# A change to a kernel

A Trainium2 kernel in raw Bass. Each change is traced through the code before it is run; then its result is given, and at the end why.

## The inputs

From the reference program:

~~~python
D_MODEL = 1024
BATCH = 1
SEQ = 512
DEPTH = 2
DEC_BATCH = 8
DEC_SEQ = 8
PAST_LEN = 256
PAGE_SIZE = 128
D_MIX = D_MODEL
D_A = D_MIX // 2
H_A = 8
DH_A = D_A // H_A
CHUNK = 128
D_B = D_MIX - D_A
H_B = 4
DV = D_B // H_B
DK = DV // 2
D_QK = H_B * 2 * DK
D_IN = 2 * D_A + 2 * D_QK + D_B
Q_BLOCK = 128
ATTN_SCALE = DK ** -0.5
NEG_INF = -1e30
N_GROUPS = 4
E_PER = 4
N_EXP = N_GROUPS * E_PER
TOP_K = 2
D_E = 256
EPS = 1e-6
kernel_name = "hymba_chunkmlp_diffattn_hmoe_step"
_drawn_inputs = setup_inputs
def setup_inputs(seed: int = 0) -> dict:
    key = jax.random.key(seed)
    ks = jax.random.split(key, 26)
    n_pages = PAST_LEN // PAGE_SIZE
    n_used = DEC_BATCH * n_pages
    n_pool = n_used + n_used // 4
    f = jnp.float32
    nrm = lambda k, shape, s: jax.random.normal(k, shape, f) * s
    gain = lambda k, shape: 1.0 + 0.02 * jax.random.normal(k, shape, f)
    page_table = jax.random.permutation(ks[4], n_pool)[:n_used].reshape(DEC_BATCH, n_pages).astype(jnp.int32)
    return {
        "x_prompt": nrm(ks[0], (BATCH, SEQ, D_MODEL), 1.0),
        "x_sample": nrm(ks[1], (DEC_BATCH, DEC_SEQ, D_MODEL), 1.0),
        "cache_k": nrm(ks[2], (DEPTH, n_pool, PAGE_SIZE, H_B, 2 * DK), 1.0),
        "cache_v": nrm(ks[3], (DEPTH, n_pool, PAGE_SIZE, H_B, DV), 1.0),
        "page_table": page_table,
        "norm1_g": gain(ks[5], (DEPTH, D_MODEL)),
        "w_in": nrm(ks[6], (DEPTH, D_MODEL, D_IN), D_MODEL ** -0.5),
        "a_vnorm_g": gain(ks[7], (DEPTH, D_A)),
        "a_ws": nrm(ks[8], (DEPTH, H_A, CHUNK, CHUNK), CHUNK ** -0.5),
        "a_bs": 1.0 + nrm(ks[9], (DEPTH, H_A, CHUNK), 0.02),
        "qn_g": gain(ks[10], (DEPTH, DK)),
        "kn_g": gain(ks[11], (DEPTH, DK)),
        "lam_q1": nrm(ks[12], (DEPTH, DK), 0.1),
        "lam_k1": nrm(ks[13], (DEPTH, DK), 0.1),
        "lam_q2": nrm(ks[14], (DEPTH, DK), 0.1),
        "lam_k2": nrm(ks[15], (DEPTH, DK), 0.1),
        "b_onorm_g": gain(ks[16], (DEPTH, DV)),
        "w_out": nrm(ks[17], (DEPTH, D_MIX, D_MODEL), D_MIX ** -0.5),
        "norm2_g": gain(ks[18], (DEPTH, D_MODEL)),
        "router_g": nrm(ks[19], (DEPTH, D_MODEL, N_GROUPS), D_MODEL ** -0.5),
        "router_e": nrm(ks[20], (DEPTH, D_MODEL, N_EXP), D_MODEL ** -0.5),
        "w_gate": nrm(ks[21], (DEPTH, N_EXP, D_MODEL, D_E), D_MODEL ** -0.5),
        "w_up": nrm(ks[22], (DEPTH, N_EXP, D_MODEL, D_E), D_MODEL ** -0.5),
        "w_down": nrm(ks[23], (DEPTH, N_EXP, D_E, D_MODEL), D_E ** -0.5),
    }
def setup_inputs(seed=0):
    import zlib
    import numpy as np
    out = dict(_drawn_inputs(seed))
    spreads = {}
    factors = {'a_vnorm_g': 8.108, 'a_bs': 9.624, 'b_onorm_g': 2.966, 'norm2_g': 4.162}
    for name, (base, spread) in spreads.items():
        noise = np.random.default_rng([zlib.crc32(name.encode()), seed]).standard_normal(out[name].shape)
        drawn = base * np.exp(spread * noise) if base else spread * noise
        out[name] = __import__('jax').numpy.asarray(drawn.astype(out[name].dtype))
    for name, factor in factors.items():
        out[name] = (out[name] * factor).astype(out[name].dtype)
    return out
~~~

## The kernel

This version passes the check below. Parts that the changes do not touch are left out, as marked.

~~~python
import math
from contextlib import ExitStack, contextmanager
import numpy as np
import concourse.bass as bass
from concourse import mybir
ALU = mybir.AluOpType
ACT = mybir.ActivationFunctionType
AX = mybir.AxisListType
F32 = mybir.dt.float32
BF16 = mybir.dt.bfloat16
P = 128
L = 2
D = 1024
KD = D // P
NT = 5
TP = 4
TOK = NT * P
NB, NS = 8, 8
NROW = NB * NS
H = 4
DK, DV = 64, 128
HA, DHA = 8, 64
PAGES = 2
NPOOL = 20
E, G, EG = 16, 4, 4
# ... lines 26 to 28 left out
W = 512
# ... lines 30 to 37 left out
EXTRA = 2 * (TP * P + NROW) // P - 1
# ... lines 39 to 49 left out
NPAR = _at
# ... lines 51 to 55 left out
C_SLOTS = slice(8 * P + NT * 4, 8 * P + NT * 4 + 24)
# ... lines 57 to 60 left out
NC16 = 4 * P + NB * NROW
# ... lines 62 to 64 left out
    def __init__(self, sem, name, totals, start=0, answers=None):
        self.sem, self.name, self.totals = sem, name, totals
# ... lines 67 to 69 left out
    def step(self, loop):
        if self.answers:
            return self.answers.step(loop)
        return self.totals.get((self.name, loop), 0)
    def inc(self, *label, by=1):
        self.local += by
        self.where[label] = (self.local, tuple(n for n, _, _ in Count.loops))
        return self.sem, by
# ... lines 78 to 84 left out
    def at(self, *label, less=0):
        local, names = (self.answers or self).where.get(label, (1 + less, ()))
        return self.sem, self.value(local - less + (self.begin if self.answers else 0), names)
    def now(self, more=0):
        return self.value(self.local + more, [n for n, _, _ in Count.loops])
TURNS = {"layer": L, "extra": EXTRA // 2}
def only_if(eng, cond, body, arrivals=(), uncounted=()):
    before = {c: c.local for c in Count.every}
    with eng.If(cond):
        body()
    after = {c: c.local for c in Count.every}
    with eng.Else():
        for c in before:
            c.local = before[c]
        if not arrivals:
            eng.drain()
        for c in before:
            if after[c] != before[c] and c not in uncounted:
                if c in arrivals:
                    eng.wait_ge(c.sem, c.now())
                eng.sem_inc(c.sem, after[c] - before[c])
                c.local = after[c]
    eng.nop()
@contextmanager
def turns(eng, name):
    before = {c: c.local for c in Count.every}
# ... lines 111 to 118 left out
def program(nc, totals, d):
    Count.loops, Count.every = [], []
    with ExitStack() as ctx:
        def sb(name, shape, dt=F32):
            return ctx.enter_context(nc.sbuf_tensor(name, shape, dt))
        def count(name, start=0, answers=None):
            return Count(ctx.enter_context(nc.semaphore(name)), name, totals, start, answers)
        h_rows = nc.dram_tensor("h_rows", [TOK, D], F32).ap()
        y_rows = nc.dram_tensor("y_rows", [2 * TOK, D], F32).ap()
        x = sb("x", [P, NT, D])
        ring = sb("ring", [P, RING, PIECE])
        hT_cols = sb("hT", [P, KD * TOK])
# ... lines 131 to 134 left out
        es = spare[:, 3072:3072 + 640].rearrange("p (b k) -> p b k", b=2)
        aTs = spare[:, 3712:3712 + 384].rearrange("p (b j k) -> p b j k", b=2, j=3)
        cat_cols = sb("cat", [P, KD * TOK])
# ... lines 138 to 143 left out
        qk = sb("qk", [P, 2 * H * TOK])
        qT, kT = (qk[:, i * H * TOK:(i + 1) * H * TOK].rearrange("p (h t) -> p h t", h=H) for i in range(2))
        hn2 = qk[:, :].rearrange("p (t n) -> p t n", t=NT)
        par = sb("par", [P, NPAR])
        ws = sb("ws", [P, HA, P])
        kc = sb("kc", [P, 2, H, PAGES * P])
        vc = sb("vc", [P, 2, PAGES, W])
        sqj = sb("sqj", [P, 2, W])
        tmp = sb("tmp", [P, W])
        o_sb = sb("o_sb", [P, 2, W])
        oT = sb("oT", [P, H, P])
        c32 = sb("c32", [P, NC32])
        c16 = sb("c16", [P, NC16], BF16)
# ... lines 157 to 161 left out
        act_sb = cat_cols[:, 1536:2048].rearrange("p (b f) -> p b f", b=2)
        actT = cat_cols[:, 2048:2560].rearrange("p (b f t) -> p b f t", b=2, f=2)
# ... lines 164 to 177 stand in the diff
        half = sb("half", [P, 64])
        pages = sb("pages", [1, NB * PAGES], mybir.dt.int32)
        ps = ctx.enter_context(nc.psum_tensor("ps", [P, 8, 512], F32))
        stat = {}
# ... lines 182 to 191 left out
        full = {u: count(f"full_{u}") for u in FIRST}
        read = {u: count(f"read_{u}", 1, full[u]) for u in FIRST}
        def bank(u, k=0):
# ... lines 195 to 201 stand in the diff
        pages_in = count("pages_in")
        k_stored, va_stored, v_stored, stored = count("k_stored"), count("va_stored"), count("v_stored"), count("stored")
        act_s, dve_s, pool_s = count("act_s"), count("dve_s"), count("pool_s")
        dve_c, pool_c = count("dve_c"), count("pool_c")
        pool_passed = ctx.enter_context(nc.semaphore("pool_passed"))
        x_ready = count("x_ready", NT)
        h_stored = count("h_stored")
        hs_in = [count(f"hs_in{b}") for b in range(2)]
        hs_used = [count(f"hs_used{b}", 1) for b in range(2)]
# ... lines 211 to 222 stand in the diff
        for n in range(E):
# ... lines 224 to 236 left out
        OT = {t: spare_turn(4 * t + 9) if t < TP - 1 else f"T{t % 2}" for t in range(NT)}
        SO_AT = {g: spare_turn(n) for n, works in SMALL.items() for name, g in works if name == "so"}
        PT_AT = {g: spare_turn(n) for n, works in SMALL.items() for name, g in works if name == "pT"}
        def extra_slots(eng, name):
            eng.wait_ge(*dve_s.at("flags"))
            eng.sem_inc(passed[name], 1)
            return eng.value_load(flags[0:1, 0:1], min_val=0, max_val=EXTRA)
        @block.sync
# ... lines 245 to 258 stand in the diff
                    sp.dma_start(ring[:, SLOT[i], :], d["w"][bass.DynSlice(l * W_LAYER + PIECE_AT[i], 1), :, :].rearrange("a p n -> (a p) n")
# ... lines 260 to 266 stand in the diff
                                i = W_LAYER + b * PER_EXPERT + j
                                sp.wait_ge(piece_used.sem, l * PER_LAYER + q * (2 * PER_EXPERT) + (i - RING + 1 + CREDIT))
# ... lines 269 to 279 stand in the diff
            sp.wait_ge(*k_stored.at("k"))
        @block.gpsimd
# ... lines 282 to 288 stand in the diff
            def rsqrt(dst, src, n, size, label):
                if Count.loops:
                    wait(pool_c.sem, pool_c.now())
                nc.gpsimd.tensor_scalar(stat["ms"][:, 0:n], src, 1.0 / size, EPS, ALU.mult, ALU.add).then_inc(*pool_c.inc())
                wait(pool_c.sem, pool_c.now())
                nc.gpsimd.tensor_tensor(dst, stat["ms"][:, 0:n], half[:, 0:n], ALU.pow).then_inc(*pool_c.inc(*label))
            def cache_load(b, l, buffer, table, arrived, used, view):
                wait(used.sem, l * NB + (b + 1))
                for g in range(PAGES):
                    page = pool.value_load(pages[0:1, b * PAGES + g:b * PAGES + g + 1], min_val=0, max_val=NPOOL - 1)
                    pool.dma_start(buffer(b % 2, g), view(d[table][bass.DynSlice(l * NPOOL + page, 1)])).then_inc(*arrived[b % 2].inc("kv", b, by=16))
            def keys_load(b, l):
                cache_load(b, l, lambda c, g: kc[:, c, :, g * P:(g + 1) * P], "ck", kc_in, kc_used, lambda a: a.rearrange("a p h t -> (a p) h t"))
# ... lines 302 to 316 stand in the diff
                wait(*dve_s.at("k", NT - 1))
                pool.dma_start(d["kp"][bass.DynSlice(l, 1), :, :, :].rearrange("a t p n -> (a p) t n"), kva[:, 0:TP, :]).then_inc(*k_stored.inc(by=16))
# ... lines 319 to 329 left out
                def head_root(t):
                    wait(*dve_s.at("sso", t))
                    rsqrt(stat["rso"][:, 4 * t:4 * t + 4], stat["sso"][:, 4 * t:4 * t + 4], 4, DV, ("rso", t))
# ... lines 333 to 340 left out
                for g in (2, 3):
                    pair_load(keys_load, g)
                    head_root(g - 2)
                    pair_load(values_load, g)
                for t in (2, 3, 4):
                    head_root(t)
                for t in range(NT):
# ... lines 348 to 354 stand in the diff
                    wait(*read["O"].at("down", *key))
# ... lines 356 to 379 stand in the diff
            pending = []
            def mm(out, lhsT, rhs, start=True, stop=True, inc=None, tr=False, loose=False):
                if tr:
                    ins = pe.transpose(out, lhsT, rhs)
                else:
                    ins = pe.matmul(out, lhsT, rhs, start=start, stop=stop, skip_group_check=loose)
# ... lines 386 to 390 left out
            def claim(u):
                pe.wait_ge(read[u].sem, full[u].now(1))
            def turn_rows(stage, t, ready):
                rows = hn2[:, t, :] if stage == "h2" else hn[:, t % 2, :]
                pe.wait_ge(*ready)
                for hf in range(2):
                    u = f"T{hf}"
                    claim(u)
                    for j in range(HALF):
                        k = hf * HALF + j
                        mm(bank(u)[:, j * P:(j + 1) * P], rows[:, k * P:(k + 1) * P], ident, tr=True,
                           inc=full[u].inc(stage, t, hf) if j == HALF - 1 else None)
# ... lines 403 to 420 stand in the diff
                            if t == 0 and k % HALF == 0:
# ... lines 422 to 502 left out
                def turn_out(t):
                    pe.wait_ge(*dve_s.at("o", t))
                    u = OT[t]
                    claim(u)
                    for h in range(H):
                        mm(bank(u)[:, h * P:(h + 1) * P], o_sb[:, t % 2, h * P:(h + 1) * P], ident, tr=True,
                           inc=full[u].inc("oT", t) if h == H - 1 else None)
# ... lines 510 to 564 left out
                def sample_out():
                    claim("O")
# ... lines 567 to 584 stand in the diff
                                arrived(i)
                            mm(bank(u), catT[:, k, t * P:(t + 1) * P], ring[:, SLOT[i], (k % HALF) * W:(k % HALF + 1) * W],
# ... lines 587 to 594 stand in the diff
                        pe.wait_ge(*read[f"T{hf}"].at("h2", t, hf))
# ... lines 596 to 604 left out
                def index_rows(g):
                    pe.wait_ge(*dve_s.at("onehot", g))
                    claim("I")
                    for n, s in enumerate(GROUPS[g]):
                        for t in range(NT):
                            mm(bank("I")[:, n * 4:n * 4 + 4], onehot[:, s % 4, t, :], rows_of[:, t, s, :] if s < E else rows_ofx[:, s - E, t, :],
                               start=(t == 0), stop=(t == NT - 1), inc=full["I"].inc("idx", g) if (n == len(GROUPS[g]) - 1 and t == NT - 1) else None)
# ... lines 612 to 647 left out
                def flush():
# ... lines 649 to 656 stand in the diff
                    if n < E:
                        up(b, ("m", n), 0, UP_AT[n])
                    if n >= 1:
# ... lines 660 to 669 stand in the diff
                        down(1 - b, ("m", n - 1), DOWN_AT[n - 1])
# ... lines 671 to 677 stand in the diff
                            turn_in(b, ("x", b), (hs_inx[b].sem, pe.snap(gathered[b])))
                            up(b, ("x", b), 0, i)
                            up(b, ("x", b), 1, i)
# ... lines 681 to 711 stand in the diff
                        act.wait_ge(*full[u].at("z", name, t))
                        if name in "kq":
                            if t >= 2:
# ... lines 715 to 724 stand in the diff
# ... lines 725 to 730 left out
                def large(name, j):
# ... lines 732 to 743 left out
                    if j >= 2:
                        act.wait_ge(*act_s.at("ssa", j - 2))
# ... lines 746 to 751 stand in the diff
                act.wait_ge(*dve_s.at("lamdot"))
                nc.scalar.activation(stat["lam"][:, 0:2], stat["lam"][:, 0:2], ACT.Exp).then_inc(*act_s.inc("lamexp"))
# ... lines 754 to 776 left out
                for n in range(len(ATT) + 2):
# ... lines 778 to 783 left out
                    for name, j in SMALL.get(n, []):
                        if name == "ss":
# ... lines 786 to 792 stand in the diff
                    act.wait_ge(*full[f"S{b}"].at("gu", *key))
                    nc.scalar.activation(sil[:, b, :], bank(f"S{b}")[:, 0:DE], ACT.Silu).then_inc(*act_s.inc("sil", *key))
# ... lines 795 to 802 left out
                for n in range(E + 1):
# ... lines 804 to 807 left out
                    if n >= 1:
# ... lines 809 to 815 stand in the diff
                            result(b, ("x", b), True)
# ... lines 817 to 833 stand in the diff
            def link(ins):
                ins.then_inc(*dve_c.inc())
# ... lines 836 to 849 stand in the diff
                    for hf in range(2):
                        dve.wait_ge(*full[f"T{hf}"].at(stage, t, hf))
# ... lines 852 to 857 stand in the diff
                    if t >= 1:
                        turned(t - 1)
# ... lines 860 to 865 left out
            with turns(dve, "layer"):
# ... lines 867 to 869 left out
                vec.tensor_tensor(ws[:, :, :], ws[:, :, :], across(c32[:, C_CAUSAL], HA, P), ALU.mult).then_inc(*dve_s.inc("ws"))
# ... lines 871 to 955 left out
                        ins = vec.tensor_tensor(groups(o, H, DV), groups(bank("O"), H, DV), wide(stat["r0"][:, 4 * (t % 2):4 * (t % 2) + 4], H, DV), ALU.mult)
                    else:
                        ins = vec.tensor_copy(o, bank("O"))
# ... lines 959 to 965 left out
                def head_scale(t):
                    o = groups(o_sb[:, t % 2, :], H, DV)
                    dve.wait_ge(*pool_c.at("rso", t))
                    vec.tensor_tensor(o, o, wide(stat["rso"][:, 4 * t:4 * t + 4], H, DV), ALU.mult).then_inc(*dve_s.inc("o", t))
                def head_turned(t):
                    u = OT[t]
                    dve.wait_ge(*full[u].at("oT", t))
                    vec.tensor_scalar(catT[:, 4:8, t * P:(t + 1) * P], groups(bank(u), H, P), par[:, PAR["on"]], par[:, PAR["keep"]],
                                      ALU.mult, ALU.mult).then_inc(*read[u].inc("oT", t))
# ... lines 975 to 978 left out
                def sample_combine(g, u):
# ... lines 980 to 983 left out
                    for rows, a, b in ((P, 0, PAGES), (64, PAGES, PAGES + 1)):
                        pt = bank(u)[0:rows, a * P:b * P].rearrange("p (j r m t) -> p j r m t", j=b - a, m=2, t=NS)
                        for j in range(b - a):
                            ins = vec.tensor_reduce(aTs[0:rows, g % 2, a + j, :].rearrange("p (r t) -> p r t", t=NS),
                                                    pt[:, j, :, :, :].rearrange("p r m t -> p r t m"), AX.X, ALU.add)
                            if j == b - a - 1 and a == PAGES:
                                ins.then_inc(*read[u].inc("pT", g))
                            else:
                                link(ins)
                def add_out(n, t):
                    u = f"S{(n * NT + t) % 2}"
                    dve.wait_ge(*full[u].at("y", n, t))
                    cols = x[:, t, n * W:(n + 1) * W]
                    vec.tensor_tensor(cols, cols, bank(u), ALU.add).then_inc(*read[u].inc("y", n, t))
# ... lines 998 to 1020 left out
# ... lines 1021 to 1037 stand in the diff
                lgg, lge = lg[:, :, 0:G], lg[:, :, G:20].rearrange("p t (g j) -> p t g j", g=G)
                def rank(out, cols, n):
# ... lines 1040 to 1065 left out
                vec.scalar_tensor_tensor(R, bank("I")[:, 0:NT * E], 1.0, M[:, :], ALU.add, ALU.mult).then_inc(*read["I"].inc("ranks"))
# ... lines 1067 to 1078 left out
                    vec.scalar_tensor_tensor(work[:, 4:4 + n], cols[:, :, 3], float(TOK), work[:, 0:n], ALU.mult, ALU.add).then_inc(*read["I"].inc("idx", g))
                    dve.wait_ge(*read["I"].at("idx", g))
                    vec.tensor_scalar(isca[:, s0:s0 + n], work[:, 4:4 + n], SKIP, None, ALU.add)
                    vec.tensor_scalar(igat[:, s0:s0 + n], work[:, 0:n], SKIP, None, ALU.add).then_inc(*dve_s.inc("idx", g))
                    dve.wait_ge(*dve_s.at("idx", g))
                def main_group(g):
                    for s in GROUPS[g]:
                        one_hot(s, R.rearrange("p (t e) -> p t e", t=NT)[:, :, s], g if s == GROUPS[g][-1] else None)
                    index(g)
# ... lines 1088 to 1100 left out
                def logits_down():
                    link(vec.tensor_reduce(stat["gm"], lgg, AX.X, ALU.max))
                    link(vec.tensor_tensor(lgg, lgg, wide(stat["gm"], NT, G), ALU.subtract))
                    link(vec.tensor_reduce(stat["em"], ex, AX.X, ALU.max))
                    link(vec.tensor_tensor(ex, ex, wide(stat["em"], NT * G, EG), ALU.subtract))
                    vec.tensor_copy(lg[:, :, G:20], stat["ex"].rearrange("p (t n) -> p t n", t=NT)).then_inc(*dve_s.inc("lgsub"))
# ... lines 1107 to 1112 left out
                    link(vec.tensor_reduce(stat["es"], ex, AX.X, ALU.add))
                    link(vec.scalar_tensor_tensor(stat["es"], stat["goh"], -1.0, stat["es"], ALU.mult, ALU.add))
                    link(vec.tensor_scalar(stat["es"], stat["es"], 1.0, 1e-30, ALU.add, ALU.max))
# ... lines 1116 to 1122 left out
                        link(vec.tensor_reduce(stat["gAB"][:, a * NT:(a + 1) * NT], work.rearrange("p (t e) -> p t e", t=NT), AX.X, ALU.add))
# ... lines 1124 to 1143 left out
                    vec.tensor_copy(flags[:, 1:1 + EXTRA], work[:, 0:EXTRA]).then_inc(*dve_s.inc("flags"))
# ... lines 1145 to 1149 left out
                def in_turned(b, key):
                    for hf in range(2):
                        dve.wait_ge(*full[f"T{hf}"].at("tr", *key, hf))
                        g = par[:, PAR["g2"]][:, hf * HALF:(hf + 1) * HALF].unsqueeze(2).to_broadcast([P, HALF, P])
                        vec.tensor_tensor(hsT[:, b, hf * HALF:(hf + 1) * HALF, :], bank(f"T{hf}").rearrange("p (j t) -> p j t", j=HALF),
                                          g, ALU.mult).then_inc(*read[f"T{hf}"].inc("tr", *key, hf))
# ... lines 1156 to 1190 stand in the diff
# ... lines 1191 to 1204 left out
        cols = blocks(w_in[l])
# ... lines 1206 to 1212 left out
    par = np.zeros((L, P, NPAR), f)
# ... lines 1214 to 1230 left out
    c32 = np.zeros((P, NC32), f)
# ... lines 1232 to 1248 left out
    c16 = np.zeros((P, NC16), f)
# ... lines 1250 to 1253 left out
    row, key = np.arange(64), np.arange(64)
# ... lines 1255 to 1282 left out
~~~

## The check

Each version is built for the chip and then run in the instruction-level simulator with its race detector on. The run must end, and the outputs must be finite and agree with the reference within bounds. A version can fail by a data race, a semaphore race, a deadlock, NaN or inf, wrong values, a read of memory that it has not written, or a refusal by the build. The simulator fills memory that was never written with NaN and refuses most reads of bytes that still belong to an earlier tile.

## Change 1, to the kernel above

~~~diff
--- before.py
+++ after.py
@@ -164,14 +164,14 @@
         onehot = cat_cols[:, 2560:3840].bitcast(BF16).rearrange("p (b t s) -> p b t s", b=4, t=NT)
         hs = hT_cols[:, 0:2 * D].rearrange("p (b n) -> p b n", b=2)
         hsT = hT_cols[:, 2 * D:4 * D].rearrange("p (b k t) -> p b k t", b=2, k=KD)
-        both = hT_cols[:, 0:4 * D].rearrange("p (b a n) -> p b a n", b=2, a=2)
+        both = [cols[:, b * 2 * D:(b + 1) * 2 * D].rearrange("p (a n) -> p a n", a=2) for cols in (hT_cols, qk) for b in range(2)]
         y_sb = hn
         rows_of = sb("rows_of", [P, NT, E, 4], BF16)
         rows_ofx = sb("rows_ofx", [P, EXTRA, NT, 4], BF16)
         M = sb("M", [P, NT * E], BF16)
         placed = cat_cols[:, 3840:4240].rearrange("p (i n) -> p i n", i=5)
         gates = cat_cols[:, 4240:4320].rearrange("p (t e) -> p t e", t=NT)
-        igat = sb("igat", [P, E + EXTRA], mybir.dt.uint32)
+        igat = sb("igat", [P, E + EXTRA + 2], mybir.dt.uint32)
         isca = sb("isca", [P, E + EXTRA], mybir.dt.uint32)
         icur = sb("icur", [P, 2, 2], mybir.dt.uint32)
         flags = sb("flags", [P, 16], mybir.dt.int32)
@@ -195,7 +195,8 @@
             return ps[:, FIRST[u] + k, :]
         landed = [count(f"landed_{s}") for s in range(RING)]
         piece_used = count("piece_used", CREDIT)
-        x_in, c_in = count("x_in"), count("c_in")
+        x_in = [count(f"x_in{t}") for t in range(NT)]
+        c32_in, c16_in = count("c32_in"), count("c16_in")
         par_in, ws_in = count("par_in"), count("ws_in")
         kc_in, vc_in = ([count(f"{n}_in{b}") for b in range(2)] for n in ("kc", "vc"))
         kc_used, vc_used = count("kc_used", 2), count("vc_used", 2)
@@ -211,12 +212,12 @@
         y_out = [count(f"y_out{b}") for b in range(2)]
         hs_inx = [count(f"hs_inx{b}") for b in range(2)]
         y_outx = [count(f"y_outx{b}") for b in range(2)]
-        y_in = [count(f"y_in{b}") for b in range(2)]
+        y_in = [count(f"y_in{b}") for b in range(4)]
         passed = {e: ctx.enter_context(nc.semaphore(f"passed_{e}")) for e in ("sp", "act", "dve", "pe")}
-        x_in_ready = (x_in.sem, 16 * NT)
         block = ctx.enter_context(nc.Block())
         GROUPS = [range(0, 2), range(2, 4), range(4, 8), range(8, 12), range(12, 16)]
         GROUPS += [range(E + 4 * i, E + 4 * i + 4) for i in range(EXTRA // 4)]
+        INDEX_AT = {0: 2, 1: 3, 2: 4, 5: 5, 7: 6}
         UP_AT = [N_DENSE + max(3 * n - 1, 0) for n in range(E)]
         DOWN_AT = [min(N_DENSE + 3 * n + 4, W_LAYER - 1) for n in range(E)]
         PIECE_AT = list(range(W_LAYER))
@@ -245,14 +246,17 @@
         def _(sp):
             for c in [*read.values(), piece_used, kc_used, vc_used, x_ready, *hs_used]:
                 sp.sem_inc(c.sem, c.begin)
-            for t in range(TP):
-                sp.dma_start(x[:, t, :], d["xp"][t * P:(t + 1) * P, :]).then_inc(*x_in.inc(by=16))
-            sp.dma_start(x[0:NROW, TP, :], d["xs"]).then_inc(*x_in.inc(by=16))
-            sp.dma_start(c32[:, :], d["c32"]).then_inc(*c_in.inc(by=16))
-            sp.dma_start(cat_cols[:, 0:NC16], d["c16"]).then_inc(*c_in.inc(by=16))
+            for t in range(NT):
+                n = NROW if t == TP else P
+                sp.dma_start(x[0:n, t, :], d["xs"] if t == TP else d["xp"][t * P:(t + 1) * P, :]).then_inc(*x_in[t].inc(by=16))
+                if t == 0:
+                    sp.dma_start(c32[:, :], d["c32"]).then_inc(*c32_in.inc(by=16))
+                    sp.dma_start(cat_cols[:, 0:NC16], d["c16"]).then_inc(*c16_in.inc(by=16))
             with turns(sp, "layer") as l:
                 for i in range(W_LAYER):
                     sp.wait_ge(piece_used.sem, l * PER_LAYER + (before_it(i) + 1 + CREDIT))
+                    if i == 0:
+                        sp.wait_ge(x_ready.sem, l * NT + 2)
                     if i == N_DENSE:
                         sp.wait_ge(*full["O"].at("o", TP - 1))
                         sp.wait_ge(*full[SO_AT[3]].at("so", 3))
@@ -260,7 +264,7 @@
                                  ).then_inc(*landed[SLOT[i]].inc("w", i, by=16))
                 n_extra = extra_slots(sp, "sp")
                 with turns(sp, "extra") as q:
-                    for b in range(2):
+                    def load_slot(b):
                         def load():
                             e = sp.value_load(flags[0:1, bass.DynSlice(q * 2 + (1 + b), 1)], min_val=0, max_val=E - 1)
                             for j in range(PER_EXPERT):
@@ -269,11 +273,16 @@
                                 sp.dma_start(ring[:, SLOT[i], :],
                                              d["w"][bass.DynSlice(l * W_LAYER + e * PER_EXPERT + (N_DENSE + j), 1), :, :].rearrange("a p n -> (a p) n")
                                              ).then_inc(*landed[SLOT[i]].inc("w", i, by=16))
-                        only_if(sp, n_extra > q * 2 + b, load, arrivals=landed)
-            sp.wait_ge(x_ready.sem, (L + 1) * NT)
-            for t in range(TP):
-                sp.dma_start(d["yp"][t * P:(t + 1) * P, :], x[:, t, :]).then_inc(*stored.inc(by=16))
-            sp.dma_start(d["ys"], x[0:NROW, TP, :]).then_inc(*stored.inc(by=16))
+                        return load
+                    def turn():
+                        slots[0]()
+                        only_if(sp, n_extra > q * 2 + 1, slots[1], arrivals=landed)
+                    slots = [load_slot(b) for b in range(2)]
+                    only_if(sp, n_extra > q * 2, turn, arrivals=landed)
+            for t in range(NT):
+                n = NROW if t == TP else P
+                sp.wait_ge(x_ready.sem, L * NT + t + 1)
+                sp.dma_start(d["ys"] if t == TP else d["yp"][t * P:(t + 1) * P, :], x[0:n, t, :]).then_inc(*stored.inc(by=16))
             sp.wait_ge(stored.sem, stored.now())
             sp.wait_ge(*v_stored.at("v"))
             sp.wait_ge(*va_stored.at("va"))
@@ -282,7 +291,6 @@
         def _(pool):
             nc.gpsimd.memset(half[:, :], -0.5).then_inc(*pool_c.inc())
             pool.dma_start(pages[:, :], d["pages"]).then_inc(*pages_in.inc(by=16))
-            pool.wait_ge(pages_in.sem, 16)
             def wait(sem, value):
                 pool.wait_ge(sem, value)
                 pool.sem_inc(pool_passed, 1)
@@ -302,15 +310,17 @@
             def values_load(b, l):
                 cache_load(b, l, lambda c, g: vc[:, c, g, :], "cv", vc_in, vc_used, lambda a: a.rearrange("a p n -> (a p) n"))
             with turns(pool, "layer") as l:
-                wait(x_ready.sem, l * NT + 1)
+                wait(read["J"].sem, l * full["J"].step("layer") + 1)
                 pool.dma_start(par[:, :], d["par"][bass.DynSlice(l, 1), :, :].rearrange("a p n -> (a p) n")).then_inc(*par_in.inc("par", by=16))
-                pool.dma_start(ws[:, :, :], d["ws"][bass.DynSlice(l, 1), :, :, :].rearrange("a p h t -> (a p) h t")).then_inc(*ws_in.inc("ws", by=16))
+                for t in range(NT):
+                    wait(*act_s.at("ss1", t))
+                    rsqrt(stat["rs"][:, t:t + 1], stat["ss"][:, t:t + 1], 1, D, ("rs1", t))
+                    if t == 2:
+                        pool.dma_start(ws[:, :, :], d["ws"][bass.DynSlice(l, 1), :, :, :].rearrange("a p h t -> (a p) h t")).then_inc(*ws_in.inc("ws", by=16))
+                wait(pages_in.sem, 16)
                 for b in range(2):
                     keys_load(b, l)
                     values_load(b, l)
-                for t in range(NT):
-                    wait(*act_s.at("ss1", t))
-                    rsqrt(stat["rs"][:, t:t + 1], stat["ss"][:, t:t + 1], 1, D, ("rs1", t))
                 for t in range(NT):
                     wait(*dve_s.at("ssk", t))
                     rsqrt(stat["rsk"][:, 8 * t:8 * t + 8], stat["ssk"][:, 8 * t:8 * t + 8], 8, DK, ("rsk", t))
@@ -348,7 +358,10 @@
                     wait(*act_s.at("ss2", t))
                     rsqrt(stat["rs"][:, t:t + 1], stat["ss"][:, t:t + 1], 1, D, ("rs2", t))
                 def gather(b, index, key, landed):
-                    wait(*hs_used[b].at("tr", *key, less=1))
+                    if key[0] == "x":
+                        wait(*hs_used[b].at("tr", *key))
+                    else:
+                        wait(*hs_used[b].at("tr", *(key if key[0] == "m" else ("m", E - 2 + b)), less=int(key[0] == "m")))
                     pool.indirect_dma_start(hs[:, b, :], None, h_rows, bass.IndirectOffsetOnAxis(index, 0),
                                             bounds_check=TOK - 1, oob_is_err=False).then_inc(*landed.inc("hs", *key, by=16))
                 def scatter(b, index, key, landed):
@@ -356,24 +369,44 @@
                     pool.indirect_dma_start(y_rows, bass.IndirectOffsetOnAxis(index, 0), y_sb[:, b, :], None,
                                             bounds_check=2 * TOK - 1, oob_is_err=False).then_inc(*landed.inc("y", *key, by=16))
                 wait(*h_stored.at("h", NT - 1))
+                def gather_main(m):
+                    wait(*dve_s.at("idx", min(g for g, es in enumerate(GROUPS) if m in es)))
+                    gather(m % 2, igat[:, m:m + 1], ("m", m), hs_in[m % 2])
+                for m in range(3):
+                    gather_main(m)
                 for n in range(E):
-                    for m in ([0, 1] if n == 0 else []) + ([n + 2] if n + 2 < E else []):
-                        wait(*dve_s.at("idx", min(g for g, es in enumerate(GROUPS) if m in es)))
-                        gather(m % 2, igat[:, m:m + 1], ("m", m), hs_in[m % 2])
+                    if n + 3 < E:
+                        gather_main(n + 3)
+                    if n == E - 2:
+                        wait(*dve_s.at("flags"))
+                        wait(*dve_s.at("idx", len(GROUPS) - 1))
+                        n_extra = pool.value_load(flags[0:1, 0:1], min_val=0, max_val=EXTRA)
+                    if n >= E - 2:
+                        def first_extra():
+                            gather(b, igat[:, E + b:E + b + 1], ("x0", b), hs_inx[b])
+                        b = n - (E - 2)
+                        only_if(pool, n_extra > b, first_extra, uncounted=hs_inx)
                     scatter(n % 2, isca[:, n:n + 1], ("m", n), y_out[n % 2])
-                wait(*dve_s.at("flags"))
-                wait(*dve_s.at("idx", len(GROUPS) - 1))
-                n_extra = pool.value_load(flags[0:1, 0:1], min_val=0, max_val=EXTRA)
                 with turns(pool, "extra") as q:
-                    for b in range(2):
-                        def move():
-                            at = bass.DynSlice(q * 2 + (E + b), 1)
-                            nc.gpsimd.tensor_copy(icur[:, b, 0:1], igat[:, at]).then_inc(*pool_c.inc())
-                            nc.gpsimd.tensor_copy(icur[:, b, 1:2], isca[:, at]).then_inc(*pool_c.inc())
+                    def move_slot(b):
+                        def out():
+                            wait(*read["O"].at("down", "x", b))
+                            nc.gpsimd.tensor_copy(icur[:, b, 1:2], isca[:, bass.DynSlice(q * 2 + (E + b), 1)]).then_inc(*pool_c.inc())
+                            wait(pool_c.sem, pool_c.now())
+                            scatter(b, icur[:, b, 1:2], ("x", b), y_outx[b])
+                        def next_in():
+                            nc.gpsimd.tensor_copy(icur[:, b, 0:1], igat[:, bass.DynSlice(q * 2 + (E + 2 + b), 1)]).then_inc(*pool_c.inc())
                             wait(pool_c.sem, pool_c.now())
                             gather(b, icur[:, b, 0:1], ("x", b), hs_inx[b])
-                            scatter(b, icur[:, b, 1:2], ("x", b), y_outx[b])
-                        only_if(pool, n_extra > q * 2 + b, move, uncounted=[*hs_inx, *y_outx])
+                        def move():
+                            out()
+                            only_if(pool, n_extra > q * 2 + (b + 2), next_in, uncounted=hs_inx)
+                        return move
+                    def turn():
+                        slots[0]()
+                        only_if(pool, n_extra > q * 2 + 1, slots[1], uncounted=[*hs_inx, *y_outx])
+                    slots = [move_slot(b) for b in range(2)]
+                    only_if(pool, n_extra > q * 2, turn, uncounted=[*hs_inx, *y_outx])
         ATT = [(i, h) for i in range(TP) for h in range(H)]
         @block.tensor
         def _(pe):
@@ -403,18 +436,19 @@
             gathered = [pe.alloc_register(f"gathered{b}") for b in range(2)]
             for reg in gathered:
                 pe.reg_mov(reg, 0)
-            pe.wait_ge(c_in.sem, 32)
-            pe.wait_ge(dve_s.sem, 1)
+            pe.wait_ge(c32_in.sem, 16)
             with turns(pe, "layer"):
-                for t in range(NT):
-                    turn_rows("h1", t, dve_s.at("hn1", t))
                 def arrived(i):
                     pe.wait_ge(*landed[SLOT[i]].at("w", i))
                 def rows(name, c):
                     for t in range(NT):
                         u = f"S{t % 2}"
-                        claim(u)
-                        if c == 0:
+                        if c > 0:
+                            claim(u)
+                        else:
+                            for j in [0, 1] if t == 0 else [t + 1] if t + 1 < NT else []:
+                                turn_rows("h1", j, dve_s.at("hn1", j))
+                            claim(u)
                             for hf in range(2):
                                 pe.wait_ge(*read[f"T{hf}"].at("h1", t, hf))
                         for k in range(KD):
@@ -567,18 +601,17 @@
                     pe.wait_ge(*read[SO_AT[3]].at("so", 3))
                     for h in range(H):
                         mm(bank("O")[:, h * P:(h + 1) * P], oT[:, h, :], ident, tr=True, inc=full["O"].inc("o", TP) if h == H - 1 else None)
-                for n in range(2):
-                    for t in range(NT):
-                        u = f"S{(n * NT + t) % 2}"
-                        if n == 0 and t == TP - 1:
-                            turn_out(t)
-                            sample_out()
-                        if n == 0 and t == TP:
-                            turn_out(t)
+                for t in range(NT):
+                    if t == TP - 1:
+                        turn_out(t)
+                        sample_out()
+                    if t == TP:
+                        turn_out(t)
+                    pe.wait_ge(*dve_s.at("mix", t))
+                    pe.wait_ge(*read[OT[t]].at("oT", t))
+                    for n in range(2):
+                        u = f"S{n}"
                         claim(u)
-                        if n == 0:
-                            pe.wait_ge(*dve_s.at("mix", t))
-                            pe.wait_ge(*read[OT[t]].at("oT", t))
                         for k in range(KD):
                             i = N_IN + 2 * n + k // HALF
                             if t == 0 and k % HALF == 0:
@@ -587,8 +620,9 @@
                                start=(k == 0), stop=(k == KD - 1), inc=full[u].inc("y", n, t) if k == KD - 1 else None)
                             if t == NT - 1 and k % HALF == HALF - 1:
                                 pending.append((piece_used, ()))
-                for t in range(NT):
-                    turn_rows("h2", t, dve_s.at("hn2", t))
+                    if t >= 1:
+                        turn_rows("h2", t - 1, dve_s.at("hn2", t - 1))
+                turn_rows("h2", NT - 1, dve_s.at("hn2", NT - 1))
                 claim("O")
                 for t in range(NT):
                     for hf in range(2):
@@ -649,8 +683,8 @@
                     claim("T0")
                     while pending:
                         mm(bank("T0")[:, 0:P], ident, ident, tr=True)
-                for g in range(3):
-                    index_rows(g)
+                index_rows(0)
+                index_rows(1)
                 turn_in(0, ("m", 0), hs_in[0].at("hs", "m", 0))
                 for n in range(E + 1):
                     b = n % 2
@@ -660,10 +694,8 @@
                         turn_act(1 - b, ("m", n - 1))
                     if n < E:
                         up(b, ("m", n), 1, UP_AT[n])
-                    if n < 2:
-                        index_rows(n + 3)
-                    if n in (4, 6):
-                        index_rows(n // 2 + 3)
+                    if n in INDEX_AT:
+                        index_rows(INDEX_AT[n])
                     if n + 1 < E:
                         turn_in(1 - b, ("m", n + 1), hs_in[1 - b].at("hs", "m", n + 1))
                     if n >= 1:
@@ -671,7 +703,7 @@
                 flush()
                 n_extra = extra_slots(pe, "pe")
                 with turns(pe, "extra") as q:
-                    for b in range(2):
+                    def work_slot(b):
                         def slot():
                             i = W_LAYER + b * PER_EXPERT
                             pe.reg_add(gathered[b], gathered[b], 16)
@@ -681,31 +713,32 @@
                             turn_act(b, ("x", b))
                             down(b, ("x", b), i + 2)
                             flush()
-                        only_if(pe, n_extra > q * 2 + b, slot)
+                        return slot
+                    def turn():
+                        slots[0]()
+                        only_if(pe, n_extra > q * 2 + 1, slots[1])
+                    slots = [work_slot(b) for b in range(2)]
+                    only_if(pe, n_extra > q * 2, turn)
         @block.scalar
         def _(act):
-            def square_rows(stage, ready):
-                for t in range(NT):
-                    act.wait_ge(*ready(t))
-                    if t:
-                        act.wait_ge(*act_s.at(stage, t - 1))
-                    nc.scalar.activation(sqbig, x[:, t, :], ACT.Square, accum_out=stat["ss"][:, t:t + 1]).then_inc(*act_s.inc(stage, t))
-                    if stage == "ss2" and t:
-                        store_rows(t - 1)
-                if stage == "ss2":
-                    store_rows(NT - 1)
             def store_rows(t):
                 act.wait_ge(*dve_s.at("hn2", t))
                 act.dma_start(h_rows[t * P:(t + 1) * P, :], hn2[:, t, :]).then_inc(*h_stored.inc("h", t, by=16))
-            sqbig = sqj[:, :, :].rearrange("p a n -> p (a n)")
-            act.wait_ge(dve_s.sem, 1)
+            sqbig = o_sb[:, :, :].rearrange("p a n -> p (a n)")
             scattered = [act.alloc_register(f"scattered{b}") for b in range(2)]
             for reg in scattered:
                 act.reg_mov(reg, 0)
             with turns(act, "layer") as l:
-                act.wait_ge(*x_in_ready)
-                square_rows("ss1", lambda t: (x_ready.sem, l * NT + (t + 1)))
-                act.wait_ge(*par_in.at("par"))
+                def square(stage, t):
+                    if t:
+                        act.wait_ge(*act_s.at(stage, t - 1))
+                    nc.scalar.activation(sqbig, x[:, t, :], ACT.Square, accum_out=stat["ss"][:, t:t + 1]).then_inc(*act_s.inc(stage, t))
+                def square_first(t):
+                    act.wait_ge(x_in[t].sem, 16)
+                    act.wait_ge(x_ready.sem, l * NT + (t + 1))
+                    square("ss1", t)
+                for t in range(3):
+                    square_first(t)
                 def evacuate(name, dst):
                     for t in range(NT):
                         u = f"S{t % 2}"
@@ -715,10 +748,10 @@
                                 act.wait_ge(*dve_s.at("ss" + name, t - 2))
                             elif name == "q":
                                 act.wait_ge(*dve_s.at("ssk", NT - 1))
-                            if name == "k" and t < 2:
-                                act.wait_ge(*act_s.at("ss1", NT - 1))
                             nc.scalar.activation(sqj[:, t % 2, :], bank(u), ACT.Square).then_inc(*act_s.inc("sq", name, t))
                             nc.scalar.copy(dst[:, t, :], bank(u)).then_inc(*read[u].inc("z", name, t))
+                            if name == "k" and t + 3 < NT:
+                                square_first(t + 3)
                         else:
                             nc.scalar.copy(dst[:, t, :], bank(u)).then_inc(*read[u].inc("z", name, t))
                 evacuate("k", kva)
@@ -746,6 +779,7 @@
                     nc.scalar.activation(sqj[:, j % 2, :], kva[:, j, :], ACT.Square, accum_out=stat["ssa"][:, j:j + 1]).then_inc(*act_s.inc("ssa", j))
                 large("va", 0)
                 large("va", 1)
+                act.wait_ge(*par_in.at("par"))
                 for t in range(NT):
                     act.wait_ge(*full[f"T{t % 2}"].at("qT", t))
                     nc.scalar.mul(qT[:, :, t * P:(t + 1) * P], bank(f"T{t % 2}").rearrange("p (h t) -> p h t", h=H), par[:, PAR["qn"]]).then_inc(*read[f"T{t % 2}"].inc("qT", t))
@@ -786,7 +820,13 @@
                             sample_probs(j)
                         if name == "so":
                             sample_values(j, spare_turn(n))
-                square_rows("ss2", lambda t: read[f"S{(NT + t) % 2}"].at("y", 1, t))
+                for t in range(NT):
+                    for n in range(2):
+                        act.wait_ge(*read[f"S{n}"].at("y", n, t))
+                    square("ss2", t)
+                    if t:
+                        store_rows(t - 1)
+                store_rows(NT - 1)
                 act.wait_ge(*dve_s.at("lgsub"))
                 nc.scalar.activation(lg[:, :, :], lg[:, :, :], ACT.Exp).then_inc(*act_s.inc("lgexp"))
                 def silu(b, key):
@@ -809,7 +849,7 @@
                         result((n - 1) % 2, ("m", n - 1), n >= 3)
                 n_extra = extra_slots(act, "act")
                 with turns(act, "extra") as q:
-                    for b in range(2):
+                    def work_slot(b):
                         def slot():
                             silu(b, ("x", b))
                             act_turned(b, ("x", b))
@@ -817,17 +857,22 @@
                             act.reg_add(scattered[b], scattered[b], 16)
                             act.wait_ge(y_outx[b].sem, act.snap(scattered[b]))
                             act.sem_inc(passed["act"], 1)
-                        only_if(act, n_extra > q * 2 + b, slot)
+                        return slot
+                    def turn():
+                        slots[0]()
+                        only_if(act, n_extra > q * 2 + 1, slots[1])
+                    slots = [work_slot(b) for b in range(2)]
+                    only_if(act, n_extra > q * 2, turn)
                 for t in range(NT):
                     n = NROW if t == TP else P
                     if t == 0:
                         act.wait_ge(*full["O"].at("down", "x", 1))
                         for b in range(2):
                             act.wait_ge(*y_out[b].at("y", "m", E - 2 + b))
-                    if t >= 2:
-                        act.wait_ge(x_ready.sem, l * NT + (NT + t - 1))
+                    if t == TP:
+                        act.wait_ge(x_ready.sem, l * NT + (NT + t - 3))
                     for a in range(2):
-                        act.dma_start(both[0:n, t % 2, a, :], y_rows[a * TOK + t * P:a * TOK + t * P + n, :]).then_inc(*y_in[t % 2].inc("y", t, by=16))
+                        act.dma_start(both[t % 4][0:n, a, :], y_rows[a * TOK + t * P:a * TOK + t * P + n, :]).then_inc(*y_in[t % 4].inc("y", t, by=16))
         @block.vector
         def _(dve):
             vec = nc.vector
@@ -836,14 +881,16 @@
                 dve.wait_ge(dve_c.sem, dve_c.now())
             vec.memset(x[NROW:P, TP, :], 0.0)
             vec.memset(oT[:, :, :], 0.0)
-            dve.wait_ge(c_in.sem, 32)
+            dve.wait_ge(c32_in.sem, 16)
+            dve.wait_ge(c16_in.sem, 16)
             vec.tensor_copy(c16[:, :], cat_cols[:, 0:NC16]).then_inc(*dve_s.inc("init"))
             rows = c32[:, C_ROWS].rearrange("p (t c) -> p t c", c=4)
             vec.tensor_copy(rows_of[:, :, :, :], rows.unsqueeze(2).to_broadcast([P, NT, E, 4]))
             vec.tensor_copy(rows_ofx[:, :, :, :], rows.unsqueeze(1).to_broadcast([P, EXTRA, NT, 4]))
-            dve.wait_ge(*x_in_ready)
-            def norm_rows(stage, stage_r, gain):
+            def norm_tile(stage, stage_r, gain):
                 def scaled(t):
+                    if stage == "h1":
+                        dve.wait_ge(x_in[t].sem, 16)
                     dve.wait_ge(*pool_c.at(stage_r, t))
                     vec.tensor_scalar(hn2[:, t, :] if stage == "h2" else hn[:, t % 2, :], x[:, t, :], stat["rs"][:, t:t + 1], None, ALU.mult).then_inc(*dve_s.inc("hn" + stage[1], t))
                 def turned(t):
@@ -852,6 +899,9 @@
                         g = par[:, PAR[gain]][:, hf * HALF:(hf + 1) * HALF].unsqueeze(2).to_broadcast([P, HALF, P])
                         vec.tensor_tensor(hT[:, hf * HALF:(hf + 1) * HALF, t * P:(t + 1) * P],
                                           bank(f"T{hf}").rearrange("p (j t) -> p j t", j=HALF), g, ALU.mult).then_inc(*read[f"T{hf}"].inc(stage, t, hf))
+                return scaled, turned
+            def norm_rows(stage, stage_r, gain):
+                scaled, turned = norm_tile(stage, stage_r, gain)
                 for t in range(NT + 1):
                     if t < NT:
                         scaled(t)
@@ -1021,17 +1071,22 @@
                 head_turned(2)
                 head_norm(3)
                 head_scale(3)
-                for t in range(TP - 1):
-                    add_out(0, t)
-                head_turned(3)
-                head_norm(TP)
-                head_scale(TP)
-                add_out(0, TP - 1)
-                head_turned(TP)
-                add_out(0, TP)
-                for t in range(NT):
-                    add_out(1, t)
-                norm_rows("h2", "rs2", "g2")
+                scaled, turned = norm_tile("h2", "rs2", "g2")
+                for t in range(NT + 1):
+                    if t < NT:
+                        add_out(0, t)
+                    if t >= 1:
+                        scaled(t - 1)
+                    if t < NT:
+                        add_out(1, t)
+                    if t >= 1:
+                        turned(t - 1)
+                    if t == TP - 2:
+                        head_turned(TP - 1)
+                        head_norm(TP)
+                        head_scale(TP)
+                    if t == TP - 1:
+                        head_turned(TP)
                 dve.wait_ge(*full["O"].at("logits"))
                 vec.tensor_copy(lg[:, :, :], bank("O")[:, 0:NT * 20].rearrange("p (t n) -> p t n", t=NT)).then_inc(*read["O"].inc("logits"))
                 dve.wait_ge(*read["O"].at("logits"))
@@ -1156,35 +1211,38 @@
                 def gated(b, key):
                     dve.wait_ge(*act_s.at("sil", *key))
                     vec.tensor_tensor(act_sb[:, b, :], sil[:, b, :], bank(f"S{b}")[:, DE:2 * DE], ALU.mult).then_inc(*read[f"S{b}"].inc("gu", *key))
-                for g in range(3):
-                    main_group(g)
-                    if g == 0:
-                        logits_down()
+                main_group(0)
+                logits_down()
+                main_group(1)
                 in_turned(0, ("m", 0))
                 for n in range(E):
-                    if n < 2:
-                        main_group(n + 3)
-                    if n in (4, 6):
-                        extra_group(n // 2 + 3)
-                    if n == 2:
+                    if n in INDEX_AT:
+                        g = INDEX_AT[n]
+                        (main_group if g < 5 else extra_group)(g)
+                    if n == 3:
                         gate_values()
-                    if n == 3:
+                    if n == 4:
                         extra_plan()
                     if n + 1 < E:
                         in_turned((n + 1) % 2, ("m", n + 1))
                     gated(n % 2, ("m", n))
                 n_extra = extra_slots(dve, "dve")
                 with turns(dve, "extra") as q:
-                    for b in range(2):
+                    def work_slot(b):
                         def slot():
                             in_turned(b, ("x", b))
                             gated(b, ("x", b))
-                        only_if(dve, n_extra > q * 2 + b, slot)
+                        return slot
+                    def turn():
+                        slots[0]()
+                        only_if(dve, n_extra > q * 2 + 1, slots[1])
+                    slots = [work_slot(b) for b in range(2)]
+                    only_if(dve, n_extra > q * 2, turn)
                 for t in range(NT):
                     n = NROW if t == TP else P
-                    dve.wait_ge(*y_in[t % 2].at("y", t))
+                    dve.wait_ge(*y_in[t % 4].at("y", t))
                     for a in range(2):
-                        ins = vec.scalar_tensor_tensor(x[0:n, t, :], both[0:n, t % 2, a, :], stat["gAB"][0:n, a * NT + t:a * NT + t + 1],
+                        ins = vec.scalar_tensor_tensor(x[0:n, t, :], both[t % 4][0:n, a, :], stat["gAB"][0:n, a * NT + t:a * NT + t + 1],
                                                        x[0:n, t, :], ALU.mult, ALU.add)
                         if a:
                             ins.then_inc(*x_ready.inc())
~~~

### Trace

1. Hunks in the diff's order.
- `both` becomes four views over `hT_cols` and `qk`; `igat` grows by two columns.
- `x_in` splits per tile; `c_in` becomes `c32_in` and `c16_in`; `y_in` has four counts; `INDEX_AT` is new.
- SP: interleaved loads, a new `x_ready` wait at `i == 0`, nested extra slots, per-tile final stores.
- Pool: `par` waits on `read["J"]`; the `rs1` steps move before the cache loads; gathers run three ahead; the extras are pipelined.
- PE: h1 turns move inside `rows`; the `y` loop is t-outer with `u = f"S{n}"`; h2 turns move inside it.
- ACT: `sqbig` moves from `sqj` to `o_sb`; `ss1` is split around the K evacuation; `ss2` waits on `read[f"S{n}"]` per tile.
- DVE: `norm_tile` is factored out; the `add_out` calls are interleaved with `scaled`/`turned` and the heads; MoE order and extras change.

2. `both`: 4·D of `hT_cols` (KD·TOK = 5120 columns) and 4·D of `qk` (2·H·TOK = 5120) both fit. Tile 4 reuses view 0; ACT then waits `l * NT + (NT + t - 3)` = 5l + 6. The count begins at 5, so 5l + 6 means tile 0 of this layer has been folded in by DVE. The reuse closes on that line.

3. Initial loads. ACT loses `act.wait_ge(dve_s.sem, 1)`. Does `square_first(4)` read `x[NROW:P, 4, :]` before the DVE memset? It runs in `evacuate("k")` at t = 1, after `full[u].at("z", "k", 1)`. That matmul follows PE's `dve_s.at("hn1", 1)`, which DVE signals after the memset and "init". Tiles 0 to 3 need only their DMA, covered by `x_in[t].sem` at 16. No fault here.

4. h1 turns. PE at t = 0 turns tiles 0 and 1, then multiplies tile 0; at t = 1 it turns 2; at t = 2 it turns 3, which needs `ss1` 3. ACT does `square_first(3)` after evacuating k tile 0, already multiplied by then. Tile 4 likewise follows k tile 1. There is no cycle.

5. Output projection, PE side. The lines now are `for n in range(2):`, `u = f"S{n}"`, `claim(u)`, and `inc=full[u].inc("y", n, t)`; of these `claim(u)` and the `inc` line stand unchanged. So (n, t) goes to bank S0 for n = 0 and to S1 for n = 1, for every t. The old formula was `S{(n * NT + t) % 2}`.

6. The reader is `add_out`, printed whole and untouched by any hunk: `u = f"S{(n * NT + t) % 2}"`, then `dve.wait_ge(*full[u].at("y", n, t))` and an add from `bank(u)`. By hand:
- (0,0): 0 % 2 gives S0, PE used S0, agrees.
- (1,0): 5 % 2 gives S1, agrees.
- (0,1): 1 % 2 gives S1, PE used S0, disagrees.
- (1,1): 6 % 2 gives S0, PE used S1, disagrees.
- (0,2) gives S0 and (1,2) gives S1, agree. Tile 3 disagrees, tile 4 agrees.

7. What does the wait for (0,1) become? `full["S1"]` never records the label ("y", 0, 1), so `at` takes the default in `where.get(label, (1 + less, ()))`, a local value of 1 with no loops. The body of `value` is left out. A first-increment target is met long before, since S1 has already carried the projections' "z" results. The lookup has a default, so this line raises no build error.

8. Is the access nevertheless ordered? DVE does `add_out(0, 0)`, `add_out(1, 0)`, then at t = 1 `add_out(0, 1)`, which reads bank S1. PE's y(1,1) into S1 follows `claim("S1")`, satisfied by the `read["S1"]` increment of `add_out(1, 0)`. From there nothing holds DVE's read of S1 apart from PE's writes of S1: the intended wait on y(0,1) is gone. The next read, `add_out(1, 1)`, takes S0 under the same kind of default wait, while PE's y(0,1) matmuls may be in that bank. `scaled(0)` sits between the two and waits for `rs2` 0, which does not depend on y(0,1). The PSUM page says that a TensorE write and a VectorE read of one bank and quadrant must be kept apart by a semaphore.

9. Could the mismatch stop the run instead? Each disagreeing tile still increments `read["S0"]` and `read["S1"]` once. `read[u]` answers through `full[u]`, where ACT's labels `f"S{n}"` exist, so the totals balance. Claims proceed, only too early. It leads to unordered accesses and wrong halves added, not to a hang.

10. `sqbig = o_sb[...]` covers both `o_sb` buffers. Is `o_sb` still live during `ss2`? `head_scale(3)` writes `o_sb[:, 1]` before the add loop, and PE reads it in `turn_out(3)` at its t = 3. ACT's `ss2` for tile 0 starts after tile 0's adds, and PE's `turn_rows("h2", 0)` at t = 1 needs it, so it overwrites head 3's data before `turn_out(3)`. That alone spoils values.

11. For `ss2` tile 2, ACT waits on `read["S0"]` and `read["S1"]` at tile 2 and on its own `ss2` 1. PE's `turn_out(3)` waits on `dve_s.at("o", 3)` and the T1 claim, neither of which includes `ss2` 2. ACT's write and PE's read of `o_sb[:, 1]` are unordered. DVE's `head_norm(4)` writes `o_sb[:, 0]` with no printed wait on `ss2` 2 either, though part of its body is left out.

12. Remaining places. `par` now waits on `read["J"]`; the users of J are left out, so whether every g2 read has ended by then is undecided here. `igat` reaches column E + 2 + b + 2q, inside the widened tensor. The nested `only_if` bodies keep their lists of counts. The first extra gathers reach buffer b after main slot E - 2 + b, through `("m", E - 2 + b)` with `less=0`.

13. Weighing. Two defects lie in the same stretch of the layer. The bank mismatch between `add_out` and PE's `u = f"S{n}"` leaves PSUM reads unordered with matmul writes from tile 1 of layer 0, and the `o_sb` scratch adds an unordered SBUF write a little later. Wrong values also follow, but they would show only in the final comparison, while the race detector works during the run. No earlier deadlock or build refusal appears in the printed lines. The forecast is a data race, first on banks S0 and S1 in the output projection.

Verdict before the run: it fails with a data race (chance of passing: 3 in 100).

### Result

The version failed with a data race.

~~~text
PsumBankConflict: PSUM bank conflict (core 0): PE WRITE(ps) and the earlier DVE READ(ps) both use PSUM bank 4, partitions 0-31, and nothing orders them: the earlier instruction is DVE instruction #223 and engine PE is only synchronized with DVE instructions through #222.
Prior Instruction I-6792 : DVE TensorTensor wait:S[full_S1]>=1 out=[dt.float32@x_set+1024:[[5120, 128], [1, 512]]] in=[dt.float32@x_set+1024:[[5120, 128], [1, 512]], dt.float32@ps_set+2048:[[4096, 128], [1, 512]]] op=AluOpType.add  update:S[read_S1]++1
Current Instruction I-3678 :  PE Matmult wait:S[read_S1]>=R[PE_tmp_3675] out=[dt.float32@ps_set+2048:[[4096, 128], [1, 512]]] in=[dt.float32@ring_set+4096:[[12288, 128], [1, 512]], dt.float32@cat_set+128:[[5120, 128], [1, 128]]] start_tensor_calc=True stop_tensor_calc=False tile_size=(128, 128) tile_position=(0, 0) 
~~~

## Why change 1 failed

Another version passed the same check. Against the failing version:

~~~diff
--- before.py
+++ after.py
@@ -352,9 +352,11 @@
                     pair_load(keys_load, g)
                     head_root(g - 2)
                     pair_load(values_load, g)
-                for t in (2, 3, 4):
-                    head_root(t)
-                for t in range(NT):
+                head_root(2)
+                head_root(3)
+                for t in range(NT):
+                    if t == 2:
+                        head_root(TP)
                     wait(*act_s.at("ss2", t))
                     rsqrt(stat["rs"][:, t:t + 1], stat["ss"][:, t:t + 1], 1, D, ("rs2", t))
                 def gather(b, index, key, landed):
@@ -724,7 +726,7 @@
             def store_rows(t):
                 act.wait_ge(*dve_s.at("hn2", t))
                 act.dma_start(h_rows[t * P:(t + 1) * P, :], hn2[:, t, :]).then_inc(*h_stored.inc("h", t, by=16))
-            sqbig = o_sb[:, :, :].rearrange("p a n -> p (a n)")
+            scratch = {"ss1": o_sb[:, :, :].rearrange("p a n -> p (a n)"), "ss2": sqj[:, :, :].rearrange("p a n -> p (a n)")}
             scattered = [act.alloc_register(f"scattered{b}") for b in range(2)]
             for reg in scattered:
                 act.reg_mov(reg, 0)
@@ -732,7 +734,7 @@
                 def square(stage, t):
                     if t:
                         act.wait_ge(*act_s.at(stage, t - 1))
-                    nc.scalar.activation(sqbig, x[:, t, :], ACT.Square, accum_out=stat["ss"][:, t:t + 1]).then_inc(*act_s.inc(stage, t))
+                    nc.scalar.activation(scratch[stage], x[:, t, :], ACT.Square, accum_out=stat["ss"][:, t:t + 1]).then_inc(*act_s.inc(stage, t))
                 def square_first(t):
                     act.wait_ge(x_in[t].sem, 16)
                     act.wait_ge(x_ready.sem, l * NT + (t + 1))
@@ -1041,7 +1043,7 @@
                             else:
                                 link(ins)
                 def add_out(n, t):
-                    u = f"S{(n * NT + t) % 2}"
+                    u = f"S{n}"
                     dve.wait_ge(*full[u].at("y", n, t))
                     cols = x[:, t, n * W:(n + 1) * W]
                     vec.tensor_tensor(cols, cols, bank(u), ALU.add).then_inc(*read[u].inc("y", n, t))
~~~

The failing version rewrites the output projection so that PE picks `u = f"S{n}"`, while `add_out` keeps `u = f"S{(n * NT + t) % 2}"`. They agree at t = 0 and part at t = 1: PE puts y(0,1) in S0 and y(1,1) in S1, but DVE reads S1 for (0,1). That label was never recorded under `full["S1"]`, so `at` falls back on `where.get(label, (1 + less, ()))`. The message shows it: `wait:S[full_S1]>=1`, long since met.

The prior instruction, I-6792, adds bank 4 into `x_set+1024`, which is tile 1, n = 0: `add_out(0, 1)`. I-3678 writes bank 4 from `cat_set+128` with `start_tensor_calc=True`: y(1,1). Its claim on `read_S1` covers DVE only through #222, by DVE's order `add_out(1, 0)`; the read is #223.

In the first kernel PE used DVE's formula, which protected the read. Setting `u = f"S{n}"` in `add_out` restores the intended wait and bank, a cure.

The deciding rule is in the PSUM page and the message: a TensorE write and a VectorE access of one bank and quadrant must be ordered. A chip would be harmed: that page reports collisions with error 1004 and wrong data, and the wrong half is added in any case.

The trace in hindsight. Steps 5 to 8 decided it. The result settles step 7's guess about the left-out `value`: the target is 1.

Step 8's `add_out(1, 1)` "takes S0 under the same kind of default wait" is never issued. `scaled(0)` ahead of it waits for rs2 0, which Pool issues after `head_root(4)`; that needs "sso" 4, likely from `head_norm(TP)` (left out), after `scaled(1)`. This deadlock was missed; the repair moves `head_root(TP)` to t == 2. Step 8's "which does not depend on y(0,1)" is false for the same reason: `head_norm(TP)` comes after `add_out(0, 2)`, which waits for y(0,2), and PE issues that after y(0,1).

ACT's ss2 0 does overwrite `o_sb`, as step 10 says, but its "That alone spoils values", step 11's ss2 2 race and step 13's "adds an unordered SBUF write a little later" and "would show only in the final comparison" do not hold for this version: PE stops at `turn_rows("h2", 0)`, so `turn_out(3)` and ss2 2 are never reached and no comparison follows (not run). The `o_sb` hazard would be real without the deadlock; the passing version lacks it, since `scratch["ss2"]` is `sqj`.

To carry over. When a loop order or bank formula changes on the producing engine, evaluate every consumer's formula at the second trip, and follow each wait across the reordered engines, Pool's included, for a cycle.
